# A change to a kernel

A Trainium2 kernel in Tile. Each change is traced through the code before it is run; then its result is given, and at the end why.

## The inputs

From the reference program:

~~~python
D_MODEL = 1024
BATCH = 1
SEQ = 256
DEPTH = 1
N_META = 16
NORM_EPS = 1e-6
HG_HEADS = 8
HG_DK = D_MODEL // HG_HEADS
HG_DV = D_MODEL // HG_HEADS
HG_WIDTH = HG_HEADS * HG_DK
HG_CHUNK = 16
MLA_HEADS = 8
QK_NOPE = 128
QK_ROPE = 64
V_HEAD = 128
Q_LORA = 256
KV_LORA = 256
ROPE_THETA = 10000.0
ATTN_BLOCK = 128
FFN_HIDDEN = ((8 * D_MODEL + 3 * 256 - 1) // (3 * 256)) * 256
IN_SIZES = (HG_WIDTH, HG_WIDTH, HG_WIDTH, HG_WIDTH,
            Q_LORA, KV_LORA, QK_ROPE,
            D_MODEL, D_MODEL)
IN_COLS = sum(IN_SIZES)
DEPTH_2 = 2
D_MIX = D_MODEL
D_CONV = D_MIX // 2
CONV_WIDTH = 31
N_HEADS = 8
HEAD_DIM = 64
D_ATTN = N_HEADS * HEAD_DIM
N_IDX_HEADS = 8
IDX_DIM = 64
TOPK_MAX = 256
Q_BLOCK = 64
POS_BLOCK = 128
LN_EPS = 1e-5
IDX_SCALE = IDX_DIM ** -0.5
IDX_W_SCALE = N_IDX_HEADS ** -0.5
DEEPNORM_ALPHA = (2.0 * DEPTH_2) ** 0.25
DEEPNORM_BETA = (8.0 * DEPTH_2) ** -0.25
D_IN = sum(IN_SIZES_2)
_drawn_inputs = setup_inputs
def setup_inputs(seed=0):
    out = dict(first_inputs(seed))
    for name, value in second_inputs(seed + 1).items():
        if name != "x":
            out[name + "_2"] = value
    return out
def setup_inputs(seed=0):
    import zlib
    import numpy as np
    out = dict(_drawn_inputs(seed))
    spreads = {}
    factors = {'b_gate': 6.228,
     'lb_logits': 2.87,
     'q_a_norm_g': 4.014,
     'kv_a_norm_g': 3.595,
     'ffn_post_g': 2.691,
     'conv_b_2': 8.0,
     'conv_ln_g_2': 8.0,
     'conv_ln_b_2': 8.0,
     'post_ln_g_2': 3.706,
     'post_ln_b_2': 4.009}
    for name, (base, spread) in spreads.items():
        noise = np.random.default_rng([zlib.crc32(name.encode()), seed]).standard_normal(out[name].shape)
        drawn = base * np.exp(spread * noise) if base else spread * noise
        out[name] = __import__('jax').numpy.asarray(drawn.astype(out[name].dtype))
    for name, factor in factors.items():
        out[name] = (out[name] * factor).astype(out[name].dtype)
    return out
~~~

## The kernel

This version passes the check below. Parts that the changes do not touch are left out, as marked.

~~~python
import math
from contextlib import ExitStack
import numpy as np
import concourse.bass as bass
import concourse.tile as tile
from concourse import mybir
from concourse._compat import with_exitstack
F32 = mybir.dt.float32
F32R = mybir.dt.float32r
BF16 = mybir.dt.bfloat16
I32 = mybir.dt.int32
AF = mybir.ActivationFunctionType
ALU = mybir.AluOpType
AX = mybir.AxisListType
PSUM = bass.MemoryType.PSUM
P = 128
D = 1024
KD = D // P
NM = 16
S = 256
L = NM + S
NH = 8
FH = 2816
KF = FH // P
DIN2 = 4168
CW = 31
PADW = CW - 1
UW = PADW + L + 2
NDVE = 1
ORDER = [4, 6, 0, 2]
TOPK = min(256, L // 4)
EPS = 1e-6
LN_EPS = 1e-5
ALPHA = 4.0 ** 0.25
NEG = -1e30
MARK = -3.4e38
BIGV = 3.0e38
W1 = NM + P
XC = ((NM, P), (NM + P, P))
C_ID = 0
C_B1 = C_ID + 128
C_B2 = C_B1 + W1
C_COS = C_B2 + L
C_SIN = C_COS + L
C_HM = C_SIN + L
C_BM = C_HM + 8
C_DL = C_BM + 16
C_END = C_DL + 32
LEVELS = (0, 1, 2, 4, 8, 16)
PR = {}
_r = 0
for _n, _c in (("mix_pre", 8), ("lb", 16), ("b_gate", 16), ("hg_norm", 1), ("qa", 2), ("kva", 2), ("ffn_pre", 8),
               ("conv_b", 8), ("ln_g", 8), ("ln_b", 8), ("post_g", 16), ("post_b", 16)):
    PR[_n] = _r
    _r += _c
NPR = _r
PARAMS = (("mix_pre", "mix_pre_g"), ("lb", "lb_logits"), ("b_gate", "b_gate"), ("hg_norm", "hg_norm_g"),
          ("qa", "q_a_norm_g"), ("kva", "kv_a_norm_g"), ("ffn_pre", "ffn_pre_g"), ("conv_b", "conv_b_2"),
          ("ln_g", "conv_ln_g_2"), ("ln_b", "conv_ln_b_2"), ("post_g", "post_ln_g_2"), ("post_b", "post_ln_b_2"))
C_CW = NPR
C_WV = C_CW + 2 * 4 * CW
C_PRM = C_WV + 2 * P
def weight_plan():
    def by_cols(name, layer, starts, width=P):
        return [(name, layer, ((c, c + width),), 0, KD) for c in starts]
    def by_rows(name, layer, kt):
        return [(name, layer, ((hf * 512, hf * 512 + 512),), k, 2) for hf in range(2) for k in range(0, kt, 2)]
    p = by_cols("w_in", 0, list(range(0, 4608, P)) + list(range(4672, 6720, P))) + by_cols("w_in", 0, [4608], 64)
    p += [("w_kv_b", 0, ((512 * i, 512 * i + 512),), 0, 2) for i in range(4)]
# ... lines 70 to 74 left out
    for l in range(2):
        p += by_cols("w_in_2", l, range(0, 4096, P)) + by_cols("w_in_2", l, [4096], 72) + by_rows("w_out_2", l, KD)
    return p
def chunk_size(ch):
    return P * ch[4] * sum(b - a for a, b in ch[2])
def pack_weights(inputs):
    parts = []
    for name, layer, cols, k0, kn in weight_plan():
        w = inputs[name][layer][k0 * P:(k0 + kn) * P]
        w = np.concatenate([w[:, a:b] for a, b in cols], axis=1) if len(cols) > 1 else w[:, cols[0][0]:cols[0][1]]
        parts.append(w.reshape(kn, P, -1).transpose(1, 0, 2).reshape(-1))
    return np.concatenate(parts)
def pack_params(inputs):
    cols = [inputs[src].reshape(-1, P).T for _, src in PARAMS]
    cv = inputs["conv_w_2"]
    cols.append(cv.reshape(2, 4 * CW, P).transpose(2, 0, 1).reshape(P, -1))
    pad = np.concatenate([cv, np.zeros((2, 1, 512), cv.dtype)], axis=1)
    cols.append(pad.reshape(2, 8, 4, 4, 4, 32).transpose(2, 5, 0, 3, 4, 1).reshape(P, -1))
    return np.ascontiguousarray(np.concatenate(cols, axis=1))
def const_tables():
    c = np.zeros((P, C_END), np.float32)
    c[:, C_ID:C_ID + P] = np.eye(P, dtype=np.float32)
    q = np.arange(P)[:, None]
    c[:, C_B1:C_B1 + W1] = np.where(np.arange(W1)[None] <= q + NM, 0.0, NEG)
    c[:, C_B2:C_B2 + L] = np.where(np.arange(L)[None] <= q + W1, 0.0, NEG)
    inv = np.float32(1.0) / (np.float32(10000.0) ** (np.arange(0, 64, 2, dtype=np.float32) / np.float32(64)))
    ang = np.arange(L, dtype=np.float32)[None, :] * inv[:, None].astype(np.float32)
# ... lines 102 to 110 left out
    for i, h in enumerate(LEVELS):
        if h == 0:
            m[:, i] = s == t
        else:
            m[:, i] = (s // (2 * h) == t // (2 * h)) & (s % (2 * h) < h) & (t % (2 * h) >= h)
    return c, m
@with_exitstack
def tile_two_blocks(ctx, tc, a, out, dbg=None):
    nc = tc.nc
    V, A, G, T = nc.vector, nc.scalar, nc.gpsimd, nc.tensor
    cp = ctx.enter_context(tc.tile_pool(name="cp", bufs=1))
    sp = ctx.enter_context(tc.tile_pool(name="sp", bufs=1))
    wp = ctx.enter_context(tc.tile_pool(name="wp", bufs=3))
    tp = ctx.enter_context(tc.tile_pool(name="tp", bufs=2))
    sm = ctx.enter_context(tc.tile_pool(name="sm", bufs=2))
    dp = ctx.enter_context(tc.tile_pool(name="dp", bufs=2, space=bass.MemoryType.DRAM))
    pa = ctx.enter_context(tc.tile_pool(name="pa", bufs=4, space=PSUM))
    pm = ctx.enter_context(tc.tile_pool(name="pm", bufs=4, space=PSUM))
    def big(tag, shape, dt=F32, name=None):
        return sp.tile(shape, dt, tag=tag, name=name or tag)
    def tmp(shape, tag, dt=F32, bufs=None, name=None):
        return tp.tile(shape, dt, tag=tag, name=name or tag, bufs=bufs)
    def psa(name="acc"):
        return pa.tile([P, 512], F32, tag="acc", name=name)
    def psm(name="mis"):
        return pm.tile([P, 512], F32, tag="mis", name=name)
    def dump(name, ap):
        if dbg and name in dbg:
            nc.sync.dma_start(dbg[name], ap)
# ... lines 140 to 142 left out
    idt = cp.tile([P, P], F32, name="idt")
# ... lines 144 to 147 left out
    prm = cp.tile([P, C_PRM], F32, name="prm")
    nc.sync.dma_start(prm[:, :NPR], a["prm"][:, :NPR])
    def par(key, i=0, n=1):
        return prm[:, PR[key] + i:PR[key] + i + n]
    ident = idt
    ones = cp.tile([P, 1], F32, name="ones")
    V.memset(ones, 1.0)
    onesln = cp.tile([P, P], F32, name="onesln")
    V.memset(onesln, 1.0 / 512)
    wrm = cp.tile([P, 1], F32, name="wrm")
    A.activation(wrm, ones, AF.Tanh)
    mhalf = cp.tile([P, 8], F32, name="mhalf")
    G.memset(mhalf, -0.5)
    def rsqrt(x, n):
        y = sm.tile([P, 8], F32, tag="rsq", name="rsq", bufs=4)
        G.tensor_tensor(y[:, :n], x, mhalf[:, :n], op=ALU.pow)
        return y
    def spans(N):
        return [(o, min(P, N - o)) for o in range(0, N, P)]
    def col_sums(acc, N):
        ps = psm("cols")
        for c, (o, n) in enumerate(spans(N)):
            T.matmul(ps[:n, c:c + 1], lhsT=acc[:, o:o + n], rhs=ones[:, 0:1], start=True, stop=True)
        return ps
    def affine_cols(ps, N, mul, add):
        x = sm.tile([P, 4], F32, tag="rsx", name="rsx")
        nfull = N // P
        V.tensor_scalar(x[:, :nfull], ps[:, :nfull], mul, add, op0=ALU.mult, op1=ALU.add)
        nt = nfull
        if N % P:
            V.memset(x[:, nfull:nfull + 1], 1.0)
            V.tensor_scalar(x[:N % P, nfull:nfull + 1], ps[:N % P, nfull:nfull + 1], mul, add, op0=ALU.mult, op1=ALU.add)
            nt += 1
        return x[:, :nt], nt
    def bcast(r, N):
        pr = psm("rb")
        for c, (o, n) in enumerate(spans(N)):
            T.matmul(pr[:, o:o + n], lhsT=r[:n, c:c + 1].broadcast_to([n, P]), rhs=ident[:n, :n], start=True, stop=True)
        return pr
    def rstd_b(acc, N, dim, eps):
        x, nt = affine_cols(col_sums(acc, N), N, 1.0 / dim, eps)
        return bcast(rsqrt(x, nt), N)
    def sumsq_init(acc, src, N):
        A.activation(acc[:, :N], src, AF.Square)
    def sumsq_add(acc, src, N):
        sq = tmp([P, L], "sq")
        A.activation(sq[:, :N], src, AF.Square)
        V.tensor_tensor(acc[:, :N], acc[:, :N], sq[:, :N], op=ALU.add)
    def split(H, Lo, src, scale=None):
        if scale is None:
            A.activation(H, src, AF.Copy)
            V.tensor_tensor(Lo, src, H.bitcast(F32), op=ALU.subtract)
        else:
            A.activation(H, src, AF.Copy, scale=scale)
            V.scalar_tensor_tensor(Lo, src, scale, H.bitcast(F32), op0=ALU.mult, op1=ALU.subtract)
    offs, o = {}, 0
    for ch in weight_plan():
        offs[ch[0], ch[1], ch[2][0][0], ch[3]] = (o, ch)
        o += chunk_size(ch)
    def load_w(name, layer, c0, k0=0):
        o, ch = offs[name, layer, c0, k0]
        n, kt = chunk_size(ch) // P, ch[4]
        raw = wp.tile([P, 1024], F32, tag="wr", name="wr")
        H = wp.tile([P, 1024], F32R, tag="wh", name="wh")
        Lo = wp.tile([P, 1024], F32R, tag="wl", name="wl")
        nc.sync.dma_start(raw[:, :n], a["wpk"][o:o + P * n].rearrange("(p n) -> p n", p=P))
        A.activation(H[:, :n], raw[:, :n], AF.Copy)
        V.tensor_tensor(Lo[:, :n], raw[:, :n], H[:, :n].bitcast(F32), op=ALU.subtract)
        return (H[:, :n].rearrange("p (k m) -> p k m", k=kt), Lo[:, :n].rearrange("p (k m) -> p k m", k=kt))
    def mm3(ps, w, x, start, stop):
        (wH, wL), (xH, xL) = w, x
        T.matmul(ps, lhsT=wH, rhs=xH, start=start, stop=False)
        T.matmul(ps, lhsT=wH, rhs=xL, start=False, stop=False)
        T.matmul(ps, lhsT=wL, rhs=xH, start=False, stop=stop)
    def gemm_tile(w, c0, mc, xk, N):
        ps = psa()
        kt = len(xk)
        H, Lo = load_w(*w, c0)
        for k in range(kt):
            mm3(ps[:mc, :N], (H[:, k], Lo[:, k]), xk[k], k == 0, k == kt - 1)
        return ps[:mc, :N]
    def ktiles(H, Lo, kt, c0, c1):
        return [(H[:, k, c0:c1], Lo[:, k, c0:c1]) for k in range(kt)]
    def mean_sq(src, acc, dim):
        jk = big("s8", [P, D], name="jk")
        A.activation(jk[:src.shape[0], :src.shape[-1]], src, AF.Square, scale=dim ** -0.5, accum_out=acc)
    ms = sm.tile([P, 4], F32, name="ms1")
    V.memset(ms, 1.0)
    xn = big("s10", [P, 2, D], name="xn")
    mn = big("s11", [NM, D], name="mn")
    mean_sq(xtok[:, 0], ms[:, 0:1], D)
    jk1 = big("s9", [P, D], name="jk1")
# ... lines 240 to 249 left out
        pt = psm()
# ... lines 251 to 254 left out
    cst = cp.tile([P, C_END - C_COS], F32, name="cst")
# ... lines 256 to 258 left out
    hm = cst[:, C_HM - C_COS:C_HM - C_COS + 8]
    biasm = cst[:16, C_BM - C_COS:C_BM - C_COS + 16]
    delta = cst[:, C_DL - C_COS:C_DL - C_COS + 32]
    cw = prm[:, C_CW:C_WV].rearrange("p (l t) -> p l t", l=2)
    wv = prm[:, C_WV:].rearrange("p (l j x) -> p l j x", l=2, j=4)
    lb = cp.tile([P, 6, 8], F32, name="lb")
# ... lines 265 to 271 left out
    c1, c0, c1h, nc1h = lb[:, 2], lb[:, 3], lb[:, 4], lb[:, 5]
    V.tensor_scalar(c1, lb[:, 1], -0.5, 0.5, op0=ALU.mult, op1=ALU.add)
    V.tensor_tensor(c0, lb[:, 1], c1, op=ALU.add)
    V.tensor_scalar(c1h, c1, 0.5, None, op0=ALU.mult)
    V.tensor_scalar(nc1h, c1, -0.5, None, op0=ALU.mult)
    hbg = cp.tile([P, 16], F32, name="hbg")
    V.tensor_scalar(hbg, par("b_gate", 0, 16), 0.5, None, op0=ALU.mult)
    gnh = cp.tile([P, 1], F32, name="gnh")
# ... lines 280 to 282 left out
    u_x = ktiles(uH, uL, KD, NM, L)
    def tanh_of(ps, N, bias=0.0):
        t = tmp([P, L], "th", bufs=2)
        A.activation(t[:, :N], ps, AF.Tanh, scale=0.5, bias=bias)
        return t[:, :N]
# ... lines 288 to 291 left out
        ps = gemm_tile(win, 1024 + h * P, P, u_all, L)
# ... lines 293 to 296 left out
        ps = gemm_tile(win, h * P, P, u_x, S)
# ... lines 298 to 306 left out
    identb = cp.tile([P, P], BF16, name="identb")
    V.tensor_copy(identb, ident)
    cbias = cp.tile([P, W1 + L], BF16, name="cbias")
    V.tensor_copy(cbias, cb32)
    bias1, bias2 = cbias[:, :W1], cbias[:, W1:]
    m2T = cp.tile([P, KD, NM], F32, name="m2T")
    pt = psm("m2")
# ... lines 314 to 339 left out
    def q_update(g, h, tot, off):
        gs = slice(4 * g, 4 * g + 4)
        nb = S // (2 * h)
        qv = Qd[:, gs].rearrange("p h (b two s) -> p h b two s", two=2, s=h)[:, :, :, 1]
        tv = tot[:, gs, off:off + 2 * nb].rearrange("p h (b two) -> p h b two", two=2)[:, :, :, 0]
        if h == 1:
            qv = qv[:, :, :, 0]
            V.tensor_tensor(qv, qv, tv, op=ALU.mult)
        else:
            V.tensor_tensor(qv, qv, tv.unsqueeze(3).broadcast_to([P, 4, nb, h]), op=ALU.mult)
# ... lines 350 to 384 left out
        ps = psm("a12")
# ... lines 386 to 392 left out
    ps = psm("amet")
# ... lines 394 to 399 left out
    dump("Amet", Amet)
    def to_tokens(srcT, Vt, g):
        for c, (o, n) in enumerate(XC):
            pt = psm("vtr")
            for j in range(4):
                T.transpose(pt[:, j * P:j * P + P], srcT[:, j, o:o + n], ident)
            A.copy(Vt[:, c, 4 * g:4 * g + 4], pt.rearrange("p (h t) -> p h t", h=4))
    def meta_part(vm, src, g):
        V.tensor_copy(vm[:, 4 * g:4 * g + 4], src[:, :, 0:NM])
    def meta_values(vm, name):
        pt = psm("vmt")
        T.transpose(pt[:, :P], vm, ident)
        Vz = big("vmz", [P, NH, P], name=name)
        V.tensor_tensor(Vz, pt[:, :P].unsqueeze(1).broadcast_to([P, NH, P]),
                        hm.unsqueeze(2).broadcast_to([P, NH, P]), op=ALU.mult)
        return Vz
# ... lines 416 to 419 left out
        ps = gemm_tile(win, 2048 + h * P, P, u_all, L)
# ... lines 421 to 426 left out
    for c in range(2):
        mso = sm.tile([P, 8], F32, tag="mso", name="mso")
# ... lines 429 to 447 left out
    dump("on", on)
    def swap_halves(dst, src):
        for b in range(4):
            s = b ^ 1
            nc.scalar.dma_start(dst[32 * b:32 * b + 32], src[32 * s:32 * s + 32])
    lat = big("s15", [P, 8, L], F32R, name="lat")
    def norm_small(c0, g_key, xk, N, i0):
        raw = tmp([P, 2, L], "x2", name="raw")
        acc = tmp([P, L], "nacc")
# ... lines 457 to 469 left out
    ps = gemm_tile(win, 4608, 64, u_all, L)
# ... lines 471 to 500 left out
    G.memset(qzv[:64, :, 1], 0.0)
    qr = big("rp0", [P, 4, L], name="qr")
    qs = big("rp1", [P, 4, L], name="qs")
    for p2 in range(4):
        H, Lo = load_w("w_q_b", 0, p2 * 384)
        for j in range(2):
            ps = psa()
            for k in range(2):
                mm3(ps[:, :S], (H[:, k, j * P:j * P + P], Lo[:, k, j * P:j * P + P]), cqn[k], k == 0, k == 1)
            A.mul(qn[:, 2 * p2 + j], ps[:, :S], mscale)
        ps = psa()
        for k in range(2):
            mm3(ps[:, :S], (H[:, k, S:384], Lo[:, k, S:384]), cqn[k], k == 0, k == 1)
        A.mul(qr[:, p2, :S], ps[:, :S], mscale)
    swap_halves(qs[:, :, :S], qr[:, :, :S])
    def rope(dst_lo, dst_hi, r, s, W, o):
        cb = cosT[:, o:o + W].unsqueeze(1).broadcast_to([P, 4, W])
        sb = sinT[:, o:o + W].unsqueeze(1).broadcast_to([P, 4, W])
        V.tensor_tensor(r, r, cb, op=ALU.mult)
        G.tensor_tensor(s, s, sb, op=ALU.mult)
        if dst_hi is None:
            V.tensor_tensor(dst_lo, r, s, op=ALU.add)
        else:
            V.tensor_tensor(r, r, s, op=ALU.add)
            A.copy(dst_lo, r[:64])
            A.copy(dst_hi, r[64:])
    rope(qzv[:64, :, 0], qzv[64:, :, 1], qr[:, :, :S], qs[:, :, :S], S, NM)
    def softmax(sc, hd, W, ps, bias):
        T.matmul(ps, lhsT=identb, rhs=bias, start=False, stop=True)
        row = sc[:, hd, :W]
        mx = sm.tile([P, 2], F32, tag="mx", name="mx", bufs=4)
        V.tensor_reduce(mx[:, 0:1], ps, axis=AX.X, op=ALU.max, negate=True)
        A.activation(row, ps, AF.Exp, bias=mx[:, 0:1], accum_out=mx[:, 1:2])
        V.reciprocal(mx[:, 1:2], mx[:, 1:2])
        A.activation(row, row, AF.Copy, scale=mx[:, 1:2])
    P1 = big("s6", [P, NH, W1], name="P1")
    P2 = big("s4", [P, NH, L], name="P2")
    for qt, (pt_, W, bias) in enumerate(((P1, W1, bias1), (P2, L, bias2))):
        for hd in range(NH):
            ps = psm("sc")
            T.matmul(ps[:, :W], lhsT=qn[:, hd, qt * P:qt * P + P], rhs=kn[:, hd, :W], start=True, stop=False)
            T.matmul(ps[:, :W], lhsT=qz[:, hd, qt * P:qt * P + P], rhs=kr[:, :W], start=False, stop=False)
            softmax(pt_, hd, W, ps[:, :W], bias)
    def transpose_p(P1, P2, PTm, mo, PT1, PT2):
        pt = psm("ptm")
        for i, src in enumerate((P1, P2)):
            pmt = tmp([P, NH, NM], "sq", name="pmt")
            A.copy(pmt, src[:, :, 0:NM])
            T.transpose(pt[:, i * P:i * P + P], pmt, ident)
        A.copy(PTm[:, mo:mo + S], pt[:, :S])
        for g in range(2):
            for src, o, dst in ((P1, NM, PT1[:, :, 0:P]), (P2, NM, PT1[:, :, P:S]), (P2, W1, PT2)):
                pt = psm("ptr")
                for j in range(4):
                    T.transpose(pt[:, j * P:j * P + P], src[:, 4 * g + j, o:o + P], ident)
                A.copy(dst[:, 4 * g:4 * g + 4], pt.rearrange("p (h t) -> p h t", h=4))
    PT1 = big("s5", [P, NH, S], name="PT1")
    PT2 = big("s9", [P, NH, P], name="PT2")
    PTm = big("amet", [P, S], name="PTm")
    transpose_p(P1, P2, PTm, 0, PT1, PT2)
    mlH = big("s7", [P, NH, S], F32R, name="mlH")
    mlL = big("s12", [P, NH, S], F32R, name="mlL")
    for hd in range(NH):
        ps = psm("pv")
        T.matmul(ps[:, :S], lhsT=Vl[:, 0, hd], rhs=PT1[:, hd], start=True, stop=False)
        T.matmul(ps[:, P:S], lhsT=Vl[:, 1, hd], rhs=PT2[:, hd], start=False, stop=False)
# ... lines 567 to 571 left out
    for h in range(NH):
        ps = gemm_tile(win, 3072 + h * P, P, u_x, S)
        t = tanh_of(ps, S)
        V.scalar_tensor_tensor(sg[:, h], t, 1.0, ps, op0=ALU.add, op1=ALU.mult)
    hgH = big("s8", [P, NH, S], F32R, name="hgH")
    hgL = big("s10", [P, NH, S], F32R, name="hgL")
    for hd in range(NH):
        pt = psm("otr")
        for c in range(2):
            T.transpose(pt[:, c * P:c * P + P], on[:, c, hd], ident)
        V.tensor_tensor(sg[:, hd], sg[:, hd], pt[:, :S], op=ALU.mult)
        split(hgH[:, hd], hgL[:, hd], sg[:, hd], gnh)
    mix = big("s15", [P, KD, S], name="mix")
    gates = {}
    for j in range(KD):
        ps = gemm_tile(win, 4672 + j * P, P, u_x, S)
        A.activation(mix[:, j], ps, AF.Tanh, scale=0.5, bias=hbg[:, j:j + 1])
    tb = big("s11", [P, KD, S], name="tb")
    for j in range(KD):
        ps = gemm_tile(win, 5696 + j * P, P, u_x, S)
        A.activation(tb[:, j], ps, AF.Tanh, scale=0.5, bias=hbg[:, 8 + j:9 + j])
    hg_k = ktiles(hgH, hgL, KD, 0, S)
    ml_k = ktiles(mlH, mlL, KD, 0, S)
    for j in range(KD):
        ps = gemm_tile(("w_hg_o", 0), j * P, P, hg_k, S)
        V.scalar_tensor_tensor(mix[:, j], mix[:, j], 1.0, ps, op0=ALU.add, op1=ALU.mult)
    mxH = big("s0", [P, KD, S], F32R, name="mxH")
    mxL = big("s1", [P, KD, S], F32R, name="mxL")
    for j in range(KD):
        ps = gemm_tile(("w_mla_o", 0), j * P, P, ml_k, S)
        V.scalar_tensor_tensor(tb[:, j], tb[:, j], 1.0, ps, op0=ALU.add, op1=ALU.mult)
        V.tensor_tensor(mix[:, j], mix[:, j], tb[:, j], op=ALU.add)
        split(mxH[:, j], mxL[:, j], mix[:, j], 0.5)
    dump("mix", mix)
    def gemm_tok(w, xk, hf, meta=None, order=None):
        pss = [psa() for _ in range(2)]
        pme = psm("meta") if meta is not None else None
        kt = len(xk)
        order = order or list(range(0, kt, 2))
        for k0 in order:
            H, Lo = load_w(*w, hf * 512, k0)
            for j in range(2):
# ... lines 614 to 620 left out
                if meta is not None:
                    T.matmul(pme[:48], lhsT=meta[:, k], rhs=H[:, j], start=st, stop=False)
                    T.matmul(pme[:48], lhsT=meta[:, k], rhs=Lo[:, j], start=False, stop=en)
        return pss if meta is None else (pss, pme)
    def row_bcast(rows):
        t = big("s13", [P, 2, D], name="gb")
        for i, row in enumerate(rows):
            nc.sync.dma_start(t[:, i], row.broadcast_to([P, D]))
        return t[:, 0], t[:, 1]
    def rms_residual(w, xk, gb, rpre=None):
        yg = big("s10", [P, 2, D], name="yg")
        mq = sm.tile([P, 2, 2], F32, tag="mq", name="mq")
# ... lines 633 to 638 left out
        m = sm.tile([P, 2], F32, tag="mq2", name="mq2")
# ... lines 640 to 643 left out
        else:
            rr = sm.tile([P, 2], F32, tag="rr", name="rr")
# ... lines 646 to 655 left out
    def feature_major(src, k):
        pt = psm("ftr")
        for c in range(2):
            T.transpose(pt[:, c * P:c * P + P], src[:, c, k * P:k * P + P], ident)
        return pt[:, :S]
    gb, gb_ffn = row_bcast((a["mix_post_g"], a["ffn_post_g"]))
    rms_residual(("w_out", 0), ktiles(mxH, mxL, KD, 0, S), gb)
    fiH = big("s0", [P, KD, S], F32R, name="fiH")
    fiL = big("s1", [P, KD, S], F32R, name="fiL")
    for j in range(KD):
        split(fiH[:, j], fiL[:, j], feature_major(xtok, j), par("ffn_pre", j))
    ms = sm.tile([P, 2], F32, name="ms2")
    for c in range(2):
        mean_sq(xtok[:, c], ms[:, c:c + 1], D)
    V.tensor_scalar(ms, ms, EPS, None, op0=ALU.add)
    r2c = cp.tile([P, 2], F32, name="r2c")
# ... lines 672 to 677 left out
    aT = ["s3", "s4", "s5"], ["s6", "s7", "s8"]
    aH = [big(aT[0][i], [P, min(8, KF - 8 * i), S], F32R, name=f"aH{i}") for i in range(3)]
    aL = [big(aT[1][i], [P, min(8, KF - 8 * i), S], F32R, name=f"aL{i}") for i in range(3)]
    wfi = ("w_ffn_in", 0)
    for j in range(KF):
        ps = gemm_tile(wfi, j * P, P, fi_k, S)
        gt = tmp([P, L], "rl", name="gt")[:, :S]
        V.tensor_tensor(gt, ps, r2b, op=ALU.mult)
        t = tanh_of(gt, S)
        V.scalar_tensor_tensor(gt, t, 1.0, gt, op0=ALU.add, op1=ALU.mult)
        ps = gemm_tile(wfi, FH + j * P, P, fi_k, S)
        V.tensor_tensor(gt, gt, ps, op=ALU.mult)
        split(aH[j // 8][:, j % 8], aL[j // 8][:, j % 8], gt, 0.5)
    rms_residual(("w_ffn_out", 0), [(aH[j // 8][:, j % 8], aL[j // 8][:, j % 8]) for j in range(KF)], gb_ffn, r2c)
    dump("h2", xtok)
    hH = big("s0", [P, KD, L], F32R, name="hH0")
    hL = big("s1", [P, KD, L], F32R, name="hL0")
    split(hH[:, :, :NM], hL[:, :, :NM], m2T)
    for j in range(KD):
        split(hH[:, j, NM:], hL[:, j, NM:], feature_major(xtok, j))
    for l in range(2):
        last = l == 1
        q0 = NM if last else 0
        NQ = L - q0
        w = ("w_in_2", l)
        k_all = ktiles(hH, hL, KD, 0, L)
        k_x = ktiles(hH, hL, KD, NM, L)
        k_q = k_x if last else k_all
        c3 = big("s3", [P, NH * P + 1200], name="c3")
        c6 = big("s6", [P, NH * W1 + 1024], name="c6")
        u2 = big("s7", [P, 4, UW], name="u2")
        G.memset(u2[:, :, :PADW], 0.0)
        G.memset(u2[:, :, PADW + L:], 0.0)
        ud = dp.tile([4 - NDVE, P, UW], F32, name="ud")
        tg = big("kmz", [P, 4, L], name="tg")
        for j in range(4):
            ps = gemm_tile(w, 512 + j * P, P, k_all, L)
            A.activation(tg[:, j], ps, AF.Tanh, scale=0.5)
        for j in range(4):
            ps = gemm_tile(w, j * P, P, k_all, L)
            V.scalar_tensor_tensor(u2[:, j, PADW:PADW + L], tg[:, j], 1.0, ps, op0=ALU.add, op1=ALU.mult)
            if j >= NDVE:
                nc.gpsimd.dma_start(ud[j - NDVE], u2[:, j])
        kw = tmp([P, L], "nacc", name="kw")
        ps = gemm_tile(w, 4096, 72, k_all, L)
        A.copy(kw[:72], ps)
        wiq = sm.tile([P, 2, 8], F32, tag="wiq", name="wiq")
        pt = psm("wit")
        for t, (o, n) in enumerate(XC):
            T.transpose(pt[:, t * 72:t * 72 + 72], kw[:72, o:o + n], ident[:72, :72])
        A.mul(wiq, pt[:, :144].rearrange("p (t c) -> p t c", t=2)[:, :, 64:72], 8.0 ** -0.5)
        kis = tmp([P, 2, L], "x2", name="kis")
        A.copy(kis[:64, 0], kw[:64])
        A.copy(kis[64:, 0], kw[:64])
        swap_halves(kis[:, 1], kis[:, 0])
        kir = big("kr", [P, L], name=f"kir{l}")
        V.tensor_tensor(kir, kis[:, 0], cosT, op=ALU.mult)
        V.tensor_tensor(kis[:, 1], kis[:, 1], sinT, op=ALU.mult)
        V.tensor_tensor(kir, kir, kis[:, 1], op=ALU.add)
        def proj4(c0, kt, N, dst, scale=1.0):
            for j in range(4):
                ps = gemm_tile(w, c0 + j * P, P, kt, N)
                A.mul(dst[:, j, :N], ps, scale)
        def zero_pad(z):
            zv = z.rearrange("p (a two) t -> p a two t", two=2)
            G.memset(zv[64:, :, 0], 0.0)
            G.memset(zv[:64, :, 1], 0.0)
            return zv[:64, :, 0], zv[64:, :, 1]
        qiz = big("s5", [P, NH, S], name="qiz")
        zlo, zhi = zero_pad(qiz)
        qr = big("rp0", [P, 4, L], name="qir")
        qs = big("rp1", [P, 4, L], name="qis")
        proj4(3584, k_x, S, qr)
        swap_halves(qs[:, :, :S], qr[:, :, :S])
        rope(zlo, zhi, qr[:, :, :S], qs[:, :, :S], S, NM)
        qz = big("s4", [P, NH, L], name="qz2")
        zlo, zhi = zero_pad(qz[:, :, :NQ])
        qr = big("rp0", [P, 4, L], name="q2r")
        qs = big("rp1", [P, 4, L], name="q2s")
        proj4(1536, k_q, NQ, qr, 0.125)
        swap_halves(qs[:, :, :NQ], qr[:, :, :NQ])
        rope(zlo, zhi, qr[:, :, :NQ], qs[:, :, :NQ], NQ, q0)
        kk = big("s9", [P, 4, L], name="kk")
        qr = big("rp0", [P, 4, L], name="k2r")
        qs = big("rp1", [P, 4, L], name="k2s")
        proj4(2048, k_all, L, qr)
        swap_halves(qs, qr)
        rope(kk, None, qr, qs, L, 0)
        sel = tmp([P, 2, L], "x2", name="sel")
        selb = big("selb", [P, 2, L], BF16, name="selb")
        for t, (W, bias) in enumerate(((W1, bias1), (L, bias2))):
            sc = sel[:, t]
            for hd in range(NH):
                ps = psm("isc")
                T.matmul(ps[:, :W], lhsT=qiz[:, hd, t * P:t * P + P], rhs=kir[:, :W], start=True, stop=True)
                rl = tmp([P, L], "rl")
                A.activation(rl[:, :W], ps[:, :W], AF.Relu, scale=0.125)
                V.scalar_tensor_tensor(sc[:, :W], rl[:, :W], wiq[:, t, hd:hd + 1], bias if hd == 0 else sc[:, :W],
                                       op0=ALU.mult, op1=ALU.add)
            if t == 1:
                dump(f"isc{l}", sc)
            left = TOPK
            while left > 0:
                m8 = sm.tile([P, 8], F32, tag="m8", name="m8")
                V.max(m8, sc[:, :W])
                if left < 8:
                    V.memset(m8[:, left:], BIGV)
                V.match_replace(out=sc[:, :W], in_to_replace=m8, in_values=sc[:, :W], imm_value=MARK)
                left -= 8
            V.tensor_scalar(sc[:, :W], sc[:, :W], 2.0 * NEG, NEG, op0=ALU.is_gt, op1=ALU.mult)
            V.tensor_tensor(selb[:, t, :W], sc[:, :W], bias, op=ALU.add)
        vT = big("hv0", [P, 4, L], name="vT2")
        proj4(2560, k_all, L, vT)
        Vt = big("s13", [P, 2, 4, P], name="Vt2")
        to_tokens(vT, Vt, 0)
        Vm = big("vmz", [P, 4, P], name="Vm2")
        pt = psm("vmt")
        vm4 = tmp([P, P], "sq", name="vm4")
        V.tensor_copy(vm4.rearrange("p (a two s) -> p a two s", a=4, two=2)[:, :, 0], vT[:, :, 0:NM])
        V.tensor_copy(vm4.rearrange("p (a two s) -> p a two s", a=4, two=2)[:, :, 1], vT[:, :, 0:NM])
        T.transpose(pt[:, :P], vm4, ident)
        for a4 in range(4):
            V.tensor_tensor(Vm[:, a4].rearrange("p (two v) -> p two v", two=2), pt[:, :P].rearrange("p (two v) -> p two v", two=2),
                            hm[:, 2 * a4:2 * a4 + 2].unsqueeze(2).broadcast_to([P, 2, 64]), op=ALU.mult)
        def silu2(c0, kt, N, dst):
            for j in range(4):
                ps = gemm_tile(w, c0 + j * P, P, kt, N)
                t = tanh_of(ps, N)
                V.scalar_tensor_tensor(dst[:, j, :N], t, 1.0, ps, op0=ALU.add, op1=ALU.mult)
        gz = big("s11", [P, 2, 4, L], name="gz")
        sza, sz = gz[:, 0], gz[:, 1]
        silu2(3072, k_q, NQ, sza)
        c = big("kmz", [P, 4, L], name="cv")
        u4 = c3[:, NH * P:].rearrange("p (g t) -> p g t", g=4)
        w4 = c6[:, NH * W1:].rearrange("p (g b m) -> p g b m", g=4, b=8)
        UT = NQ + 28
        def conv_pe(j):
            G.tensor_tensor(w4.rearrange("p g b m -> p (g b) m"), wv[:, l, j].unsqueeze(2).broadcast_to([P, 32, 32]),
                            delta.unsqueeze(1).broadcast_to([P, 32, 32]), op=ALU.mult)
            for tau in range(4):
                nc.gpsimd.dma_start(u4[32 * tau:32 * tau + 32, :, :UT],
                                    ud[j - NDVE, :, q0 + tau:q0 + tau + UT].rearrange("(g c) t -> c g t", g=4))
            ps = psa("cvp")
            for b in range(8):
                for g in range(4):
                    T.matmul(ps[32 * g:32 * g + 32, :NQ], lhsT=w4[:, g, b], rhs=u4[:, g, 4 * b:4 * b + NQ],
                             start=b == 0, stop=b == 7)
            A.activation(c[:, j, :NQ], ps[:, :NQ], AF.Identity, bias=par("conv_b", 4 * l + j))
        for j in range(NDVE, 3):
            conv_pe(j)
        PTm = big("amet", [P, L], name="PTm2")
        if not last:
            ps = psm("scm")
            for hd in range(NH):
                T.matmul(ps[:NM, hd * NM:hd * NM + NM], lhsT=qz[:, hd, 0:NM], rhs=kk[:, hd // 2, 0:NM], start=True, stop=True)
            Pm = tmp([NM, NH, NM], "sq", name="pm")
            V.tensor_tensor(Pm, ps[:NM, :P].rearrange("p (h s) -> p h s", h=NH),
                            biasm.unsqueeze(1).broadcast_to([NM, NH, NM]), op=ALU.add)
            mm_ = sm.tile([NM, 2, NH], F32, tag="mm_", name="mm_")
            V.tensor_reduce(mm_[:, 0], Pm, axis=AX.X, op=ALU.max)
            V.tensor_tensor(Pm, Pm, mm_[:, 0].unsqueeze(2).broadcast_to([NM, NH, NM]), op=ALU.subtract)
            A.activation(Pm, Pm, AF.Exp)
            V.tensor_reduce(mm_[:, 1], Pm, axis=AX.X, op=ALU.add)
            V.reciprocal(mm_[:, 1], mm_[:, 1])
            V.tensor_tensor(Pm, Pm, mm_[:, 1].unsqueeze(2).broadcast_to([NM, NH, NM]), op=ALU.mult)
            pt = psm("pmt")
            T.transpose(pt[:, :NM], Pm, ident[:NM, :NM])
            A.copy(PTm[:, :NM], pt[:, :NM])
        P1 = c6[:, :NH * W1].rearrange("p (h k) -> p h k", h=NH)
        P2 = big("s8", [P, NH, L], name="P22")
        for t, (pp, W) in enumerate(((P1, W1), (P2, L))):
            for hd in range(NH):
                ps = psm("sc")
                qo = (NM - q0) + t * P
                T.matmul(ps[:, :W], lhsT=qz[:, hd, qo:qo + P], rhs=kk[:, hd // 2, :W], start=True, stop=False)
                softmax(pp, hd, W, ps[:, :W], selb[:, t, :W])
        PT1 = big("s5", [P, NH, S], name="PT12")
        PT2 = c3[:, :NH * P].rearrange("p (h k) -> p h k", h=NH)
        transpose_p(P1, P2, PTm, NM, PT1, PT2)
        yH = big("s12", [P, KD, L], F32R, name=f"yH{l}")
        yL = big("s15", [P, KD, L], F32R, name=f"yL{l}")
        for a4 in range(4):
            ps = psm("pv")
            T.matmul(ps[:, q0:L], lhsT=Vm[:, a4], rhs=PTm[:, q0:L], start=True, stop=False)
            for j in range(2):
                hd = 2 * a4 + j
                T.matmul(ps[64 * j:64 * j + 64, W1:L], lhsT=Vt[:, 1, a4, 64 * j:64 * j + 64], rhs=PT2[:, hd], start=False, stop=False)
                T.matmul(ps[64 * j:64 * j + 64, NM:L], lhsT=Vt[:, 0, a4, 64 * j:64 * j + 64], rhs=PT1[:, hd], start=False, stop=True)
            V.tensor_tensor(sza[:, a4, :NQ], sza[:, a4, :NQ], ps[:, q0:L], op=ALU.mult)
            split(yH[:, 4 + a4, :NQ], yL[:, 4 + a4, :NQ], sza[:, a4, :NQ], 0.5)
        silu2(1024, k_q, NQ, sz)
        conv_pe(3)
        for j in range(NDVE):
            V.tensor_scalar(c[:, j, :NQ], u2[:, j, q0:q0 + NQ], cw[:, l, j:j + 1], par("conv_b", 4 * l + j), op0=ALU.mult, op1=ALU.add)
            for tap in range(1, CW):
                V.scalar_tensor_tensor(c[:, j, :NQ], u2[:, j, q0 + tap:q0 + tap + NQ], cw[:, l, 4 * tap + j:4 * tap + j + 1],
                                       c[:, j, :NQ], op0=ALU.mult, op1=ALU.add)
        dump(f"cv{l}", c)
        acc = tmp([P, L], "nacc")
        V.tensor_tensor(acc[:, :NQ], c[:, 0, :NQ], c[:, 1, :NQ], op=ALU.add)
        for j in (2, 3):
            V.tensor_tensor(acc[:, :NQ], acc[:, :NQ], c[:, j, :NQ], op=ALU.add)
        pmu = psm("mu")
        T.matmul(pmu[:, :NQ], lhsT=onesln, rhs=acc[:, :NQ], start=True, stop=True)
        acc = tmp([P, L], "nacc")
        for j in range(4):
            V.tensor_tensor(c[:, j, :NQ], c[:, j, :NQ], pmu[:, :NQ], op=ALU.subtract)
            (sumsq_init if j == 0 else sumsq_add)(acc, c[:, j, :NQ], NQ)
        rb = rstd_b(acc, NQ, 512, LN_EPS)
        for j in range(4):
            V.scalar_tensor_tensor(c[:, j, :NQ], c[:, j, :NQ], par("ln_g", 4 * l + j), rb[:, :NQ], op0=ALU.mult, op1=ALU.mult)
            A.activation(c[:, j, :NQ], c[:, j, :NQ], AF.Identity, bias=par("ln_b", 4 * l + j))
            t = tanh_of(c[:, j, :NQ], NQ)
            V.scalar_tensor_tensor(c[:, j, :NQ], t, 1.0, c[:, j, :NQ], op0=ALU.add, op1=ALU.mult)
            V.tensor_tensor(c[:, j, :NQ], c[:, j, :NQ], sz[:, j, :NQ], op=ALU.mult)
            split(yH[:, j, :NQ], yL[:, j, :NQ], c[:, j, :NQ], 0.25)
        dump(f"y{l}", yH.bitcast(F32))
        gb, bb = row_bcast((a["post_ln_g_2"][l:l + 1], a["post_ln_b_2"][l:l + 1]))
        xo = NM - q0
        y_k = ktiles(yH, yL, KD, xo, NQ)
        w2 = ("w_out_2", l)
        n = big("s10", [P, 2, D], name="n")
        bst = sm.tile([P, 3, 2, 6], F32, tag="bst", name="bst")
        mv = sm.tile([P, 3, 4], F32, tag="mv", name="mv")
        meta = None
        if not last:
            meta = big("s6", [P, KD, 48], F32R, name="ym")
            nm = big("s11", [NM, D], name="nm")
            mtok2 = big("s4", [NM, D], name="mtok2")
            nc.sync.dma_start(mtok2, a["meta_tokens_2"])
            A.copy(meta[:, :, 0:NM], yH[:, :, 0:NM].bitcast(F32))
            A.copy(meta[:, :, NM:32], yH[:, :, 0:NM].bitcast(F32))
            A.copy(meta[:, :, 32:48], yL[:, :, 0:NM].bitcast(F32))
        for hf in range(2):
            sl = slice(hf * 512, hf * 512 + 512)
            res = gemm_tok(w2, y_k, hf, meta, ORDER)
            pss = res if last else res[0]
            for c in range(2):
# ... lines 916 to 927 left out
        if not last:
# ... lines 929 to 935 left out
            for j in range(KD):
                pt = psm("ftr")
                T.transpose(pt[:, :NM], nm[:, j * P:j * P + P], ident[:NM, :NM])
                for c, (o, m) in enumerate(XC):
                    T.transpose(pt[:, o:o + m], n[:, c, j * P:j * P + P], ident)
                hf32 = tmp([P, L], "rl", name="hf32")
                V.tensor_scalar(hf32, pt[:, :L], par("post_g", 8 * l + j), par("post_b", 8 * l + j), op0=ALU.mult, op1=ALU.add)
                split(hH[:, j], hL[:, j], hf32)
            for c in range(2):
# ... lines 945 to 954 left out
_RAW = ['x', 'meta_tokens', 'meta_tokens_2', 'mix_post_g', 'ffn_post_g', 'post_ln_g_2', 'post_ln_b_2']
def given_arrays(inputs):
    inputs = {k: np.asarray(v) for k, v in inputs.items()}
    given = {name: np.ascontiguousarray(inputs[name]) for name in _RAW}
    given["wpk"] = pack_weights(inputs)
    given["prm"] = pack_params(inputs)
    given["cst"], given["msk"] = const_tables()
    return given
def kernel(**inputs):
    import concourse.bacc as _bacc
# ... lines 965 to 967 left out
    for name, arr in given_arrays(inputs).items():
        arrays[f"in_{name}_dram"] = arr
        args[name] = nc.dram_tensor(f"in_{name}_dram", arr.shape, mybir.dt.from_np(arr.dtype), kind="ExternalInput").ap()
    out = nc.dram_tensor("out_0_dram", (1, S, D), F32, kind="ExternalOutput").ap()
    with tile.TileContext(nc, schedule_with_timeline_sim=True) as tc:
        tile_two_blocks(tc, args, out)
    r = _run(nc, [arrays], core_ids=[0])
    return r.results[0]["out_0_dram"]
~~~

## The check

Each version is built for the chip and then run in the instruction-level simulator with its race detector on. The run must end, and the outputs must be finite and agree with the reference within bounds. A version can fail by a data race, a semaphore race, a deadlock, NaN or inf, wrong values, a read of memory that it has not written, or a refusal by the build. The simulator fills memory that was never written with NaN and refuses most reads of bytes that still belong to an earlier tile. Tile gives a tile its slot at its first write; tiles of one tag take their slots in the order in which the code first writes them, while other ready work may be reordered; a deadlock over slots is found when the kernel is built.

## Change 1, to the kernel above

~~~diff
--- before.py
+++ after.py
@@ -27,7 +27,7 @@
 PADW = CW - 1
 UW = PADW + L + 2
 NDVE = 1
-ORDER = [4, 6, 0, 2]
+ORDER = [0,2,4,6]
 TOPK = min(256, L // 4)
 EPS = 1e-6
 LN_EPS = 1e-5
@@ -705,6 +705,39 @@
         k_q = k_x if last else k_all
         c3 = big("s3", [P, NH * P + 1200], name="c3")
         c6 = big("s6", [P, NH * W1 + 1024], name="c6")
+        def proj4(c0, kt, N, dst, scale=1.0):
+            for j in range(4):
+                ps = gemm_tile(w, c0 + j * P, P, kt, N)
+                A.mul(dst[:, j, :N], ps, scale)
+        def zero_pad(z):
+            zv = z.rearrange("p (a two) t -> p a two t", two=2)
+            G.memset(zv[64:, :, 0], 0.0)
+            G.memset(zv[:64, :, 1], 0.0)
+            return zv[:64, :, 0], zv[64:, :, 1]
+        def silu2(c0, kt, N, dst):
+            for j in range(4):
+                ps = gemm_tile(w, c0 + j * P, P, kt, N)
+                t = tanh_of(ps, N)
+                V.scalar_tensor_tensor(dst[:, j, :N], t, 1.0, ps, op0=ALU.add, op1=ALU.mult)
+        gz = big("s11", [P, 2, 4, L], name="gz")
+        sza, sz = gz[:, 0], gz[:, 1]
+        u4 = c3[:, NH * P:].rearrange("p (g t) -> p g t", g=4)
+        w4 = c6[:, NH * W1:].rearrange("p (g b m) -> p g b m", g=4, b=8)
+        UT = NQ + 28
+        def conv_pe(j):
+            G.tensor_tensor(w4.rearrange("p g b m -> p (g b) m"), wv[:, l, j].unsqueeze(2).broadcast_to([P, 32, 32]),
+                            delta.unsqueeze(1).broadcast_to([P, 32, 32]), op=ALU.mult)
+            for tau in range(4):
+                nc.gpsimd.dma_start(u4[32 * tau:32 * tau + 32, :, :UT],
+                                    ud[j - NDVE, :, q0 + tau:q0 + tau + UT].rearrange("(g c) t -> c g t", g=4))
+            ps = psa("cvp")
+            for b in range(8):
+                for g in range(4):
+                    T.matmul(ps[32 * g:32 * g + 32, :NQ], lhsT=w4[:, g, b], rhs=u4[:, g, 4 * b:4 * b + NQ],
+                             start=b == 0, stop=b == 7)
+            A.activation(c[:, j, :NQ], ps[:, :NQ], AF.Identity, bias=par("conv_b", 4 * l + j))
+        yH = big("s12", [P, KD, L], F32R, name=f"yH{l}")
+        yL = big("s15", [P, KD, L], F32R, name=f"yL{l}")
         u2 = big("s7", [P, 4, UW], name="u2")
         G.memset(u2[:, :, :PADW], 0.0)
         G.memset(u2[:, :, PADW + L:], 0.0)
@@ -718,6 +751,7 @@
             V.scalar_tensor_tensor(u2[:, j, PADW:PADW + L], tg[:, j], 1.0, ps, op0=ALU.add, op1=ALU.mult)
             if j >= NDVE:
                 nc.gpsimd.dma_start(ud[j - NDVE], u2[:, j])
+        c = big("kmz", [P, 4, L], name="cv")
         kw = tmp([P, L], "nacc", name="kw")
         ps = gemm_tile(w, 4096, 72, k_all, L)
         A.copy(kw[:72], ps)
@@ -734,15 +768,6 @@
         V.tensor_tensor(kir, kis[:, 0], cosT, op=ALU.mult)
         V.tensor_tensor(kis[:, 1], kis[:, 1], sinT, op=ALU.mult)
         V.tensor_tensor(kir, kir, kis[:, 1], op=ALU.add)
-        def proj4(c0, kt, N, dst, scale=1.0):
-            for j in range(4):
-                ps = gemm_tile(w, c0 + j * P, P, kt, N)
-                A.mul(dst[:, j, :N], ps, scale)
-        def zero_pad(z):
-            zv = z.rearrange("p (a two) t -> p a two t", two=2)
-            G.memset(zv[64:, :, 0], 0.0)
-            G.memset(zv[:64, :, 1], 0.0)
-            return zv[:64, :, 0], zv[64:, :, 1]
         qiz = big("s5", [P, NH, S], name="qiz")
         zlo, zhi = zero_pad(qiz)
         qr = big("rp0", [P, 4, L], name="qir")
@@ -750,6 +775,21 @@
         proj4(3584, k_x, S, qr)
         swap_halves(qs[:, :, :S], qr[:, :, :S])
         rope(zlo, zhi, qr[:, :, :S], qs[:, :, :S], S, NM)
+        conv_pe(1)
+        vT = big("hv0", [P, 4, L], name="vT2")
+        proj4(2560, k_all, L, vT)
+        Vt = big("s13", [P, 2, 4, P], name="Vt2")
+        to_tokens(vT, Vt, 0)
+        Vm = big("vmz", [P, 4, P], name="Vm2")
+        pt = psm("vmt")
+        vm4 = tmp([P, P], "sq", name="vm4")
+        V.tensor_copy(vm4.rearrange("p (a two s) -> p a two s", a=4, two=2)[:, :, 0], vT[:, :, 0:NM])
+        V.tensor_copy(vm4.rearrange("p (a two s) -> p a two s", a=4, two=2)[:, :, 1], vT[:, :, 0:NM])
+        T.transpose(pt[:, :P], vm4, ident)
+        for a4 in range(4):
+            V.tensor_tensor(Vm[:, a4].rearrange("p (two v) -> p two v", two=2), pt[:, :P].rearrange("p (two v) -> p two v", two=2),
+                            hm[:, 2 * a4:2 * a4 + 2].unsqueeze(2).broadcast_to([P, 2, 64]), op=ALU.mult)
+        conv_pe(2)
         qz = big("s4", [P, NH, L], name="qz2")
         zlo, zhi = zero_pad(qz[:, :, :NQ])
         qr = big("rp0", [P, 4, L], name="q2r")
@@ -757,12 +797,8 @@
         proj4(1536, k_q, NQ, qr, 0.125)
         swap_halves(qs[:, :, :NQ], qr[:, :, :NQ])
         rope(zlo, zhi, qr[:, :, :NQ], qs[:, :, :NQ], NQ, q0)
-        kk = big("s9", [P, 4, L], name="kk")
-        qr = big("rp0", [P, 4, L], name="k2r")
-        qs = big("rp1", [P, 4, L], name="k2s")
-        proj4(2048, k_all, L, qr)
-        swap_halves(qs, qr)
-        rope(kk, None, qr, qs, L, 0)
+        conv_pe(3)
+        silu2(1024, k_q, NQ, sz)
         sel = tmp([P, 2, L], "x2", name="sel")
         selb = big("selb", [P, 2, L], BF16, name="selb")
         for t, (W, bias) in enumerate(((W1, bias1), (L, bias2))):
@@ -786,45 +822,12 @@
                 left -= 8
             V.tensor_scalar(sc[:, :W], sc[:, :W], 2.0 * NEG, NEG, op0=ALU.is_gt, op1=ALU.mult)
             V.tensor_tensor(selb[:, t, :W], sc[:, :W], bias, op=ALU.add)
-        vT = big("hv0", [P, 4, L], name="vT2")
-        proj4(2560, k_all, L, vT)
-        Vt = big("s13", [P, 2, 4, P], name="Vt2")
-        to_tokens(vT, Vt, 0)
-        Vm = big("vmz", [P, 4, P], name="Vm2")
-        pt = psm("vmt")
-        vm4 = tmp([P, P], "sq", name="vm4")
-        V.tensor_copy(vm4.rearrange("p (a two s) -> p a two s", a=4, two=2)[:, :, 0], vT[:, :, 0:NM])
-        V.tensor_copy(vm4.rearrange("p (a two s) -> p a two s", a=4, two=2)[:, :, 1], vT[:, :, 0:NM])
-        T.transpose(pt[:, :P], vm4, ident)
-        for a4 in range(4):
-            V.tensor_tensor(Vm[:, a4].rearrange("p (two v) -> p two v", two=2), pt[:, :P].rearrange("p (two v) -> p two v", two=2),
-                            hm[:, 2 * a4:2 * a4 + 2].unsqueeze(2).broadcast_to([P, 2, 64]), op=ALU.mult)
-        def silu2(c0, kt, N, dst):
-            for j in range(4):
-                ps = gemm_tile(w, c0 + j * P, P, kt, N)
-                t = tanh_of(ps, N)
-                V.scalar_tensor_tensor(dst[:, j, :N], t, 1.0, ps, op0=ALU.add, op1=ALU.mult)
-        gz = big("s11", [P, 2, 4, L], name="gz")
-        sza, sz = gz[:, 0], gz[:, 1]
-        silu2(3072, k_q, NQ, sza)
-        c = big("kmz", [P, 4, L], name="cv")
-        u4 = c3[:, NH * P:].rearrange("p (g t) -> p g t", g=4)
-        w4 = c6[:, NH * W1:].rearrange("p (g b m) -> p g b m", g=4, b=8)
-        UT = NQ + 28
-        def conv_pe(j):
-            G.tensor_tensor(w4.rearrange("p g b m -> p (g b) m"), wv[:, l, j].unsqueeze(2).broadcast_to([P, 32, 32]),
-                            delta.unsqueeze(1).broadcast_to([P, 32, 32]), op=ALU.mult)
-            for tau in range(4):
-                nc.gpsimd.dma_start(u4[32 * tau:32 * tau + 32, :, :UT],
-                                    ud[j - NDVE, :, q0 + tau:q0 + tau + UT].rearrange("(g c) t -> c g t", g=4))
-            ps = psa("cvp")
-            for b in range(8):
-                for g in range(4):
-                    T.matmul(ps[32 * g:32 * g + 32, :NQ], lhsT=w4[:, g, b], rhs=u4[:, g, 4 * b:4 * b + NQ],
-                             start=b == 0, stop=b == 7)
-            A.activation(c[:, j, :NQ], ps[:, :NQ], AF.Identity, bias=par("conv_b", 4 * l + j))
-        for j in range(NDVE, 3):
-            conv_pe(j)
+        kk = big("s9", [P, 4, L], name="kk")
+        qr = big("rp0", [P, 4, L], name="k2r")
+        qs = big("rp1", [P, 4, L], name="k2s")
+        proj4(2048, k_all, L, qr)
+        swap_halves(qs, qr)
+        rope(kk, None, qr, qs, L, 0)
         PTm = big("amet", [P, L], name="PTm2")
         if not last:
             ps = psm("scm")
@@ -854,8 +857,6 @@
         PT1 = big("s5", [P, NH, S], name="PT12")
         PT2 = c3[:, :NH * P].rearrange("p (h k) -> p h k", h=NH)
         transpose_p(P1, P2, PTm, NM, PT1, PT2)
-        yH = big("s12", [P, KD, L], F32R, name=f"yH{l}")
-        yL = big("s15", [P, KD, L], F32R, name=f"yL{l}")
         for a4 in range(4):
             ps = psm("pv")
             T.matmul(ps[:, q0:L], lhsT=Vm[:, a4], rhs=PTm[:, q0:L], start=True, stop=False)
@@ -865,8 +866,7 @@
                 T.matmul(ps[64 * j:64 * j + 64, NM:L], lhsT=Vt[:, 0, a4, 64 * j:64 * j + 64], rhs=PT1[:, hd], start=False, stop=True)
             V.tensor_tensor(sza[:, a4, :NQ], sza[:, a4, :NQ], ps[:, q0:L], op=ALU.mult)
             split(yH[:, 4 + a4, :NQ], yL[:, 4 + a4, :NQ], sza[:, a4, :NQ], 0.5)
-        silu2(1024, k_q, NQ, sz)
-        conv_pe(3)
+        silu2(3072, k_q, NQ, sza)
         for j in range(NDVE):
             V.tensor_scalar(c[:, j, :NQ], u2[:, j, q0:q0 + NQ], cw[:, l, j:j + 1], par("conv_b", 4 * l + j), op0=ALU.mult, op1=ALU.add)
             for tap in range(1, CW):
~~~

### Trace

1. Hunks in order.
   - `ORDER` becomes `[0,2,4,6]`, the k order in `gemm_tok`.
   - `proj4`, `zero_pad`, `silu2`, `gz` (tag s11), `u4` (in c3, s3), `w4` (in c6, s6), `conv_pe`, `yH` (s12) and `yL` (s15) are defined at the top of the layer body.
   - `c` (kmz) is created after the u2 loop.
   - `conv_pe(1)`, the vT/Vt/Vm block and `conv_pe(2)` follow the index-query rope.
   - `conv_pe(3)` and `silu2(1024, k_q, NQ, sz)` follow the q rope, and the kk block moves behind the selection loop.
   - The old call `silu2(3072, k_q, NQ, sza)` is removed; a new one stands after the `a4` loop, in place of `silu2(1024...)` and `conv_pe(3)`.

2. `ORDER`: does the new order break accumulation? `order = order or list(range(0, kt, 2))` gives [0,2,4,6] for kt = 8, the sequence that calls without an order use. The lines setting `st` and `en` are left out. The same k pairs are covered once each, with offsets 0, 2, 4, 6 present in `offs` through `by_rows`.

3. Early `tile()` calls: can slots cycle? A slot is taken at first write, so early `yH`, `yL` and `gz` calls take nothing. In kmz, tg is read for the last time in the u2 loop, before `conv_pe(1)` first writes `c`. c6 and c3 are first written by `conv_pe(1)`; in layer 0 the earlier s3 and s6 tiles were aH0 and aL0, whose reader `rms_residual` comes earlier. In layer 1 the earlier s6 tile is ym, read in layer 0's `gemm_tok`. All precede in code order.

4. Closure names: `conv_pe` uses `c`, `l`, `ud`, `UT`. `c = big("kmz"...)` runs before the first call, and nothing between rebinds `c` in the outer function; the `c` in `to_tokens` is local. `ud` is assigned before the calls.

5. `conv_pe` data: for j=1, `ud[0]` was written by the gpsimd DMA in the u2 loop, columns 0 to 303. With NQ = 272, UT = 300 and tau = 3, the read ends at column 303, within UW = 304. w4 starts at NH*W1 = 1152 and takes 1024 columns; P1 takes 0 to 1151. u4 starts at 1024, with PT2 below it. The three calls reuse w4 and u4 in sequence, and Tile orders those writes after the earlier matmul reads.

6. Moved vT block: vT (hv0) is written by `proj4`, then read by `to_tokens`; Vt (s13) and Vm (vmz) are read only by the PV loop. `hm` and `ident` are ready. The kk block still precedes the scm and sc matmuls, and rp0/rp1 go in order through qir, q2r, k2r.

7. Who writes `sza` before its first read? `sza = gz[:, 0]`, `sz = gz[:, 1]`. The first write to gz is now `silu2(1024, k_q, NQ, sz)`, which fills columns 1088 to 2175 of the tile and gives gz its s11 slot. Half 0, columns 0 to 1087, gets no write there.

8. The PV loop at a4 = 0 in layer 0 runs `V.tensor_tensor(sza[:, a4, :NQ], sza[:, a4, :NQ], ps[:, q0:L], op=ALU.mult)`, reading columns 0 to 271 of half 0. Its only other producer, `silu2(3072, k_q, NQ, sza)`, is issued after the loop has traced a4 = 3 (columns 816 to 1087). Tile's dependency follows the code order: that later write must wait for the reads, so reordering cannot supply the values earlier.

9. What do those bytes hold? s11 has one buffer. Its earlier holders include mn ([16, 1024]) and tb ([128, 8*256], 2048 columns), so columns 0 to 271 still hold tb's data. gz has not written them, and the simulator refuses such a read.

10. Even without refusal, the following `split(yH[:, 4 + a4, :NQ], ...)` would take stale gates, and the late silu result has no reader, since the rest of the layer uses `sz` and yH only. That would be a secondary wrong-value fault.

11. Weighing: steps 2 to 6 close, with unseen lines in `gemm_tok` and `rms_residual` not decisive. The read in step 8 is certain on every schedule and occurs in layer 0, before any output is written. The forecast is a refused read of bytes in gz's first half that still belong to an earlier s11 tile.

Verdict before the run: it reads memory that it has not written, or goes out of bounds (chance of passing: 2 in 100).

### Result

The version read memory that it had not written, or went out of bounds.

~~~text
RuntimeError: Attempt to read data for sbuf tensor gz_5821 (id: 683) accessed memory that's potentially conflicting with
  - tb_2778 (line 130, id: 307)
~~~

## Trying a fix

Steps 7 to 9 found this fault: `gz_5821` (id 683) is the layer's s11 tile, and `tb_2778` (id 307, line 130) is the earlier tile they name. The repair must place `silu2(3072, k_q, NQ, sza)` before the `a4` loop, leaving every other move intact.

~~~diff
--- before.py
+++ after.py
@@ -858,4 +858,5 @@
         PT2 = c3[:, :NH * P].rearrange("p (h k) -> p h k", h=NH)
         transpose_p(P1, P2, PTm, NM, PT1, PT2)
+        silu2(3072, k_q, NQ, sza)
         for a4 in range(4):
             ps = psm("pv")
@@ -867,5 +868,4 @@
             V.tensor_tensor(sza[:, a4, :NQ], sza[:, a4, :NQ], ps[:, q0:L], op=ALU.mult)
             split(yH[:, 4 + a4, :NQ], yL[:, 4 + a4, :NQ], sza[:, a4, :NQ], 0.5)
-        silu2(3072, k_q, NQ, sza)
         for j in range(NDVE):
             V.tensor_scalar(c[:, j, :NQ], u2[:, j, q0:q0 + NQ], cw[:, l, j:j + 1], par("conv_b", 4 * l + j), op0=ALU.mult, op1=ALU.add)
~~~

All four `sza` blocks are now written over `:NQ` before the `a4` loop multiplies them, in both layers, and no tile or space is added. `silu2` takes one acc bank at a time from four, and `hH` and `hL` stay live until the layer's end. The remaining risk is a fault that the refused read hid, in the early convolutions or in the unseen `st` and `en` lines under the new `ORDER`. Both look sound from the printed code. Chance of passing: 88 in 100.

The patched version passed the check.

The run confirms that the patched version passes in the simulator (it was not run on a chip). The patch cures the fault by supplying the gates, and gives up only the call's place after the PV loop. The new `ORDER` and early `conv_pe` calls passed only together. The forecast's "`hH` and `hL` stay live until the layer's end" does not hold. In both layers the last matmuls that take them as inputs are those of this `silu2`, before the loop.

## Why change 1 failed

The rule is that most reads may meet only bytes that their own tile has written; it comes from the check, which refuses most reads of bytes that still belong to an earlier tile. In the kernel before the change, `silu2(3072, k_q, NQ, sza)` right after `sza, sz = gz[:, 0], gz[:, 1]` protected the product. A chip would be harmed too (not run): by the code, stale values would enter `yH` and `yL`.

The trace in hindsight. The forecast was right, by the true cause; steps 7 to 9 decided it. False in step 5: "the read ends at column 303"; with tau = 3 and UT = 300 the last column read is 302, still within 304. False in step 10: "uses `sz` and yH only"; `yL` is used as well, in `ktiles(yH, yL, KD, xo, NQ)` and `meta`. Its point that the late silu result has no reader holds, and the patched version removes that effect with the same move. Step 2 left the unseen `st` and `en` lines open; the patched version keeps the new `ORDER` and passes with it.

To carry over. When calls that fill views of one shared tile are moved or swapped, find for each view the producer that stands before its first read. An in-place multiply counts as a read, and a write to a separate view of the tile fills none of those bytes.
